# A change to a kernel

A Trainium2 kernel in Tile for eight cores. Each change is traced through the code before it is run; then its result is given, and at the end why.

## The inputs

From the reference program:

~~~python
D_MODEL = 2048
BATCH = 1
SEQ = 1024
DEPTH = 1
CHUNK = 64
Q_BLOCK = 128
N_MIXERS = 4
BRANCH = D_MODEL
EPS = 1e-6
NEG_INF = -1e30
DIFF_V_DIM = 256
DIFF_HEADS = BRANCH // DIFF_V_DIM
DIFF_QK_DIM = DIFF_V_DIM // 2
BAND_HEAD_DIM = 64
BAND_HEADS = BRANCH // BAND_HEAD_DIM
BAND_PAST_CHUNKS = 8
BAND_PAST = BAND_PAST_CHUNKS * CHUNK
BAND_LEN = BAND_PAST + CHUNK
REL_CLIP = 256
FOX_HEAD_DIM = 128
FOX_HEADS = BRANCH // FOX_HEAD_DIM
POOL_WINDOWS = (2, 4, 8, 16)
POOL_GROUP = BRANCH // len(POOL_WINDOWS)
kernel_name = "hybrid_interleaved_streaming_encoder"
_drawn_inputs = setup_float32
def setup_float32(seed: int = 0) -> dict:
    key = jax.random.key(0)
    ks = jax.random.split(key, 24)
    f32 = jnp.float32
    def nrm(k, shape, scale):
        return jax.random.normal(k, shape, f32) * scale
    D, W = D_MODEL, BRANCH
    return {
        "x": nrm(ks[0], (BATCH, SEQ, D), 1.0),
        "c": nrm(ks[1], (BATCH, D), 1.0),
        "ada_w": nrm(ks[2], (DEPTH, D, 3 * D), 0.5 * D ** -0.5),
        "ada_b": nrm(ks[3], (DEPTH, 3 * D), 0.02),
        "norm_pre": 1.0 + nrm(ks[4], (DEPTH, D), 0.05),
        "norm_post": 1.0 + nrm(ks[5], (DEPTH, D), 0.05),
        "diff_w_in": nrm(ks[6], (D, 4 * W), D ** -0.5),
        "diff_w_out": nrm(ks[7], (W, D), W ** -0.5),
        "diff_lambda_q1": nrm(ks[8], (DIFF_QK_DIM,), 0.1),
        "diff_lambda_k1": nrm(ks[9], (DIFF_QK_DIM,), 0.1),
        "diff_lambda_q2": nrm(ks[10], (DIFF_QK_DIM,), 0.1),
        "diff_lambda_k2": nrm(ks[11], (DIFF_QK_DIM,), 0.1),
        "diff_subln": 1.0 + nrm(ks[12], (DIFF_V_DIM,), 0.05),
        "band_w_in": nrm(ks[13], (D, 4 * W), D ** -0.5),
        "band_w_out": nrm(ks[14], (W, D), W ** -0.5),
        "band_rel_bias": nrm(ks[15], (BAND_HEADS, 2 * REL_CLIP + 1), 0.5),
        "fox_w_in": nrm(ks[16], (D, 4 * W + FOX_HEADS), D ** -0.5),
        "fox_w_out": nrm(ks[17], (W, D), W ** -0.5),
        "fox_forget_bias": 2.0 + nrm(ks[18], (FOX_HEADS,), 0.5),
        "pool_w_in": nrm(ks[19], (D, 2 * W), D ** -0.5),
        "pool_w_out": nrm(ks[20], (W, D), W ** -0.5),
        "pool_group_w": nrm(ks[21], (len(POOL_WINDOWS), POOL_GROUP, POOL_GROUP), POOL_GROUP ** -0.5),
        "pool_scale": 1.0 + nrm(ks[22], (W,), 0.1),
    }
def setup_float32(seed=0):
    import zlib
    import numpy as np
    out = dict(_drawn_inputs(seed))
    spreads = {}
    factors = {'norm_pre': 3.249,
     'norm_post': 3.669,
     'diff_lambda_q1': 6.293,
     'diff_lambda_k1': 8.0,
     'diff_lambda_q2': 6.444,
     'diff_lambda_k2': 5.28,
     'diff_subln': 4.149}
    for name, (base, spread) in spreads.items():
        noise = np.random.default_rng([zlib.crc32(name.encode()), seed]).standard_normal(out[name].shape)
        drawn = base * np.exp(spread * noise) if base else spread * noise
        out[name] = __import__('jax').numpy.asarray(drawn.astype(out[name].dtype))
    for name, factor in factors.items():
        out[name] = (out[name] * factor).astype(out[name].dtype)
    return out
def setup_inputs():
    return {k: jnp.asarray(v).astype(jnp.bfloat16) for k, v in setup_float32(0).items()}
~~~

## The kernel

This version passes the check below.

~~~python
from contextlib import ExitStack
import concourse.bass as bass
from concourse import mybir
ALL = [list(range(8))]
ACT = mybir.ActivationFunctionType
ALU = mybir.AluOpType
AX = mybir.AxisListType
BF = mybir.dt.bfloat16
F32 = mybir.dt.float32
D = 2048
S = 1024
KT = 16
EPS = 1e-6
LAMBDA_INIT = 0.8 - 0.6
QK_SCALE = 128 ** -0.5
def input_shard_spec():
    return {}
def kernel(tc, ins, outs):
    nc = tc.nc
    out = outs[0]
    x = ins["x"][0]
    ada_w = ins["ada_w"][0]
    ada_b = ins["ada_b"]
    w_in = ins["diff_w_in"]
    w_out = ins["diff_w_out"]
    with ExitStack() as ctx:
        const = ctx.enter_context(tc.sbuf_pool(name="const", bufs=1))
        big = ctx.enter_context(tc.sbuf_pool(name="big", bufs=1))
        wk = ctx.enter_context(tc.sbuf_pool(name="wk", bufs=2))
        st = ctx.enter_context(tc.sbuf_pool(name="st", bufs=4))
        early_ctx = ExitStack()
        early = early_ctx.enter_context(tc.sbuf_pool(name="early", bufs=1))
        ps_acc = ctx.enter_context(tc.psum_pool(name="ps_acc", bufs=2))
        ps_s = ctx.enter_context(tc.psum_pool(name="ps_s", bufs=2))
        ps_o = ctx.enter_context(tc.psum_pool(name="ps_o", bufs=2))
        def acc(shape, dt, name):
            return ps_acc.tile(shape, dt, name=name, tag="acc")
        def spb(shape, dt, name):
            return ps_s.tile(shape, dt, name=name, tag="sp")
        def ob(shape, dt, name):
            return ps_o.tile(shape, dt, name=name, tag="o")
        pid = nc.sync.partition_id()
        c0 = nc.sync.snap(pid * 256)
        r16 = nc.sync.snap(pid * 16)
        identf = const.tile([128, 128], F32, name="identf")
        nc.gpsimd.memset(identf[:], 0.0)
        nc.gpsimd.affine_select(
            out=identf[:], in_=identf[:], pattern=[[-1, 128]], compare_op=ALU.not_equal,
            fill=1.0, base=0, channel_multiplier=1)
        ident = const.tile([128, 128], BF, name="ident")
        nc.vector.tensor_copy(ident[:], identf[:])
        quad = const.tile([128, 128], F32, name="quad")
        nc.gpsimd.memset(quad[:], 0.0)
        for b in range(-96, 97, 32):
            nc.gpsimd.affine_select(
                out=quad[:], in_=quad[:], pattern=[[-1, 128]], compare_op=ALU.not_equal,
                fill=1.0, base=b, channel_multiplier=1)
        half = const.tile([128, 1], F32, name="half")
        nc.vector.memset(half[:], -0.5)
        mq = const.tile([1, 128], BF, name="mq")
        nc.vector.memset(mq[:], 0.0)
        nc.vector.memset(mq[:, 0:64], 1.0)
        mk = const.tile([1, 64], BF, name="mk")
        nc.vector.memset(mk[:], -1e30)
        ones = const.tile([1, 32], BF, name="ones")
        nc.vector.memset(ones[:], 1.0)
        cg = const.tile([32, 128], BF, name="cg")
        nc.sync.dma_start(out=cg[0:16, :], in_=ins["c"][0].rearrange("(a b) -> a b", b=128))
        nc.sync.dma_start(out=cg[16:32, :], in_=ins["norm_pre"][0].rearrange("(a b) -> a b", b=128))
        lqk = early.tile([128, 4, 128], BF, name="lqk")
        for i, nme in enumerate(("q1", "k1", "q2", "k2")):
            nc.scalar.dma_start(out=lqk[:, i, :],
                                in_=ins["diff_lambda_" + nme][:].unsqueeze(0).to_broadcast([128, 128]))
        gsub = const.tile([128, 256], BF, name="gsub")
        nc.scalar.dma_start(out=gsub[:], in_=ins["diff_subln"][:].unsqueeze(0).to_broadcast([128, 256]))
        xown = early.tile([128, D], BF, name="xown")
        nc.sync.dma_start(out=xown[:], in_=x.rearrange("(t r) c -> t r c", t=8)[:, bass.ds(r16, 16), :])
        ada = early.tile([128, KT, 2, 256], BF, name="ada")
        adag = early.tile([128, KT, 256], BF, name="adag")
        w_sb = big.tile([128, KT, 4, 256], BF, name="w_sb", tag="w_sb")
        aw = ada_w.rearrange("(kt p) n -> p kt n", p=128)
        ww = w_in.rearrange("(kt p) n -> p kt n", p=128)
        for k in range(0, KT, 4):
            for g in range(2):
                nc.sync.dma_start(out=ada[:, k:k + 4, g, :],
                                  in_=aw[:, k:k + 4, bass.ds(c0 + g * D, 256)])
        brow = const.tile([1, 3, 256], BF, name="brow")
        nc.sync.dma_start(out=brow[:], in_=ada_b.rearrange("o (g c) -> o g c", g=3)[:, :, bass.ds(c0, 256)])
        def load_w(g, fence):
            if fence is not None:
                nc.vector.tensor_copy(w_sb[0:1, 0, g, 0:1], fence)
            nc.sync.dma_start(out=w_sb[:, :, g, :], in_=ww[:, :, bass.ds(c0 + g * D, 256)])
        load_w(2, None)
        cgp = ob([128, 32], BF, "cgp")
        nc.tensor.transpose(cgp[:], cg[:], ident[0:32, 0:32])
        cgs = const.tile([128, 32], F32, name="cgs")
        nc.vector.tensor_copy(cgs[:], cgp[:])
        th = const.tile([128, KT], F32, name="th")
        nc.scalar.activation(th[:], cgs[:, 0:16], ACT.Tanh, scale=0.5)
        cact = const.tile([128, KT], BF, name="cact")
        nc.vector.tensor_scalar(th[:], th[:], 0.5, 0.5, ALU.mult, ALU.add)
        nc.vector.tensor_tensor(cact[:], th[:], cgs[:, 0:16], ALU.mult)
        hT = big.tile([128, 64, 16, KT], BF, name="hT")
        orecv = [big.tile([32, 8, 256], BF, name=f"orecv{b}") for b in range(4)]
        mall = const.tile([8, 512], BF, name="mall")
        gall = const.tile([1, 8, 256], BF, name="gall")
        HP = [(0, 1), (1, 2), (2, 4), (4, 8)]
        cc1 = ExitStack()
        cc = cc1.enter_context(tc.collective(
            replica_groups=ALL, shared_outs=[hT[:], mall[:], gall[:]] + [o[:] for o in orecv[0:3]],
            sems=2 + len(HP) + 3))
        sem_mod, sem_gate = cc.sems[0:2]
        sem_h = cc.sems[2:2 + len(HP)]
        sem_o = list(cc.sems[2 + len(HP):])
        mp = acc([1, 512], F32, "mp")
        for k in range(KT):
            nc.tensor.matmul(mp[:], lhsT=cact[:, k:k + 1], rhs=ada[:, k, :, :],
                             start=(k == 0), stop=(k == KT - 1))
        mrow = const.tile([1, 512], BF, name="mrow")
        nc.vector.tensor_tensor(mrow[:], mp[:], brow[:, 0:2, :].rearrange("p a b -> p (a b)"), ALU.add)
        n = cc.remote_dma_broadcast_einops(mall[:], mrow[:], remote_sem=sem_mod, repeat="R p c -> S (R p) c")
        cc.wait_inc(sem_mod, n, acquire=[mall[:]])
        ss = st.tile([128, 1], F32, name="ss")
        junk = early.tile([128, D], BF, name="junk")
        nc.scalar.activation(junk[:], xown[:], ACT.Square, scale=D ** -0.5, accum_out=ss[:])
        nc.vector.tensor_scalar(ss[:], ss[:], EPS, None, ALU.add)
        rs = st.tile([128, 1], F32, name="rs")
        nc.gpsimd.tensor_tensor(rs[:], ss[:], half[:], ALU.pow)
        xnf = early.tile([128, D], F32, name="xnf")
        nc.vector.tensor_scalar(xnf[:], xown[:], rs[:], None, ALU.mult)
        xp = []
        for q in range(2):
            tp = spb([128, 8, 128], F32, "tp")
            for kk in range(8):
                k = q * 8 + kk
                nc.tensor.transpose(tp[:, kk, :], xnf[:, k * 128:(k + 1) * 128], identf[:])
            xp.append(tp)
        modp = ob([128, 4, 8], BF, "modp")
        for j in range(4):
            nc.tensor.transpose(modp[:, j, :], mall[:, j * 128:(j + 1) * 128], ident[0:8, 0:8])
        acol = const.tile([128, 8, 2], F32, name="acol")
        bcol = const.tile([128, 8, 2], F32, name="bcol")
        nc.vector.tensor_copy(bcol[:], modp[:, 0:2, :].rearrange("p j r -> p r j"))
        nc.vector.tensor_scalar(acol[:], modp[:, 2:4, :].rearrange("p j r -> p r j"), 1.0, None, ALU.add)
        nc.vector.tensor_tensor(acol[:], acol[:], cgs[:, 16:32].rearrange("p (r j) -> p r j", j=2), ALU.mult)
        acol2 = acol[:].rearrange("p r j -> p (r j)")
        bcol2 = bcol[:].rearrange("p r j -> p (r j)")
        def send_h(i, ho):
            ta, tb = HP[i]
            tot = 0
            for t in range(ta, tb):
                tot += cc.remote_dma_broadcast_einops(
                    hT[:, t * 8:(t + 1) * 8].rearrange("p r j k -> p r (j k)"),
                    ho[:, t - ta].rearrange("p j k -> p (j k)"),
                    remote_sem=sem_h[i], repeat="R p c -> S p R c")
            cc.wait_inc(sem_h[i], tot, acquire=[hT[:, ta * 8:tb * 8]])
        def cols(c):
            return c.unsqueeze(1).to_broadcast([128, 32, c.shape[1]])
        hown01 = early.tile([128, 2, 16, KT], BF, name="hown01")
        hown23 = early.tile([128, 2, 16, KT], BF, name="hown23")
        hown47 = early.tile([128, 4, 16, KT], BF, name="hown47")
        for n01, ho in enumerate((hown01, hown23)):
            hm = early.tile([128, 32, KT], F32, name=f"hm{n01}")
            for q in range(2):
                nc.vector.tensor_tensor(
                    hm[:, :, q * 8:(q + 1) * 8],
                    xp[q][:, :, n01 * 32:(n01 + 1) * 32].rearrange("p k j -> p j k"),
                    cols(acol2[:, q * 8:(q + 1) * 8]), ALU.mult)
            nc.vector.tensor_tensor(ho[:].rearrange("p t j k -> p (t j) k"), hm[:], cols(bcol2), ALU.add)
            if n01 == 0:
                send_h(0, ho[:, 0:1])
                send_h(1, ho[:, 1:2])
        load_w(3, hown23[0:1, 0, 0, 0:1])
        send_h(2, hown23)
        for k in range(KT):
            src = xp[k // 8][:, k % 8, 64:128].rearrange("p (t j) -> p t j", j=16)
            nc.scalar.activation(hown47[:, :, :, k], src, ACT.Identity,
                                 scale=acol2[:, k:k + 1], bias=bcol2[:, k:k + 1])
            if k == 11:
                load_w(1, hown47[0:1, 0, 0, 0:1])
                load_w(0, hown47[0:1, 0, 0, 0:1])
        send_h(3, hown47)
        nc.sync.dma_start(out=adag[:], in_=aw[:, :, bass.ds(c0 + 2 * D, 256)])
        gpost = const.tile([128, 512], BF, name="gpost")
        for g in range(4):
            nc.sync.dma_start(out=gpost[g * 32:(g + 1) * 32, :],
                              in_=ins["norm_post"][:, g * 512:(g + 1) * 512].to_broadcast([32, 512]))
        xres = big.tile([128, 4, 512], BF, name="xres")
        for t in range(8):
            for g in range(4):
                p0 = g * 32 + (t % 2) * 16
                nc.sync.dma_start(
                    out=xres[p0:p0 + 16, t // 2, :],
                    in_=x[bass.ds(r16 + t * 128, 16), g * 512:(g + 1) * 512])
        lprod = early.tile([128, 2, 128], F32, name="lprod")
        lqk4 = lqk[:].rearrange("p (a b) c -> p a b c", b=2)
        nc.vector.tensor_tensor(lprod[:], lqk4[:, :, 0, :], lqk4[:, :, 1, :], ALU.mult)
        ls = const.tile([128, 2], F32, name="ls")
        nc.vector.reduce_sum(ls[:], lprod[:], axis=AX.X)
        le = const.tile([128, 2], F32, name="le")
        nc.scalar.activation(le[:], ls[:], ACT.Exp)
        neglam = const.tile([128, 1], F32, name="neglam")
        nc.vector.tensor_tensor(neglam[:], le[:, 1:2], le[:, 0:1], ALU.subtract)
        nc.vector.tensor_scalar(neglam[:], neglam[:], -LAMBDA_INIT, None, ALU.add)
        gs = const.tile([128, 256], BF, name="gs")
        nc.vector.tensor_scalar(gs[:], gsub[:], 0.5 * (1.0 - LAMBDA_INIT), None, ALU.mult)
        qkT = big.tile([128, 4, S], BF, name="qkT")
        v_sb = big.tile([128, 8, 256], BF, name="v_sb")
        zg = big.tile([128, 8, 256], BF, name="zg")
        def evac_v(t, p):
            nc.vector.tensor_copy(v_sb[:, t, :], p)
        def evac_z(t, p):
            tz = wk.tile([128, 256], F32, name="tz")
            nc.scalar.activation(tz[:], p, ACT.Tanh, scale=0.5)
            sz = wk.tile([128, 256], BF, name="sz")
            nc.vector.scalar_tensor_tensor(sz[:], tz[:], 1.0, p, ALU.add, ALU.mult)
            nc.gpsimd.tensor_tensor(zg[:, t, :], sz[:], gs[:], ALU.mult)
        def proj(t, ga, gb):
            p = acc([128, (gb - ga) * 256], F32, "pvz")
            for k in range(KT):
                nc.tensor.matmul(p[:], lhsT=hT[:, t * 8:(t + 1) * 8, :, k], rhs=w_sb[:, k, ga:gb, :],
                                 start=(k == 0), stop=(k == KT - 1))
            return p
        def proj_vz(t):
            p = proj(t, 2, 4)
            evac_v(t, p[:, 0:256])
            evac_z(t, p[:, 256:512])
        def proj_qk(b):
            for m in (0, 2, 1, 3):
                p = acc([128, 512], F32, "pqk")
                g, mm = divmod(m, 2)
                for k in range(KT):
                    nc.tensor.matmul(p[:], lhsT=w_sb[:, k, g, mm * 128:(mm + 1) * 128],
                                     rhs=hT[:, b * 32:(b + 1) * 32, :, k],
                                     start=(k == 0), stop=(k == KT - 1))
                nc.scalar.activation(qkT[:, m, b * 512:(b + 1) * 512], p[:], ACT.Copy,
                                     scale=QK_SCALE if g == 0 else 1.0)
        def scores(i):
            nk = (i + 1) * 128
            sums = st.tile([128, 2], F32, name="sums")
            mx = st.tile([128, 2], F32, name="mx")
            P = []
            for m in range(2):
                sp = spb([128, 1024], F32, "sp")
                for c in range(0, nk, 512):
                    w = min(512, nk - c)
                    last = c + w == nk
                    nc.tensor.matmul(sp[:, c:c + w], lhsT=qkT[:, m, i * 128:(i + 1) * 128],
                                     rhs=qkT[:, 2 + m, c:c + w], start=True, stop=not last)
                    if last:
                        nc.tensor.matmul(sp[:, nk - 64:nk], lhsT=mq[:], rhs=mk[:], start=False, stop=True)
                nc.vector.tensor_reduce(mx[:, m:m + 1], sp[:, 0:nk], axis=AX.X, op=ALU.max, negate=True)
                pm = wk.tile([128, S], BF, name=f"pm{m}")
                nc.scalar.activation(pm[:, 0:nk], sp[:, 0:nk], ACT.Exp, bias=mx[:, m:m + 1],
                                     accum_out=sums[:, m:m + 1])
                P.append(pm)
            return P, sums
        def attend(i, cc, P, sums):
            nk = (i + 1) * 128
            tot = st.tile([128, 2], F32, name="tot")
            nc.vector.reciprocal(tot[:], sums[:])
            nl = st.tile([128, 1], F32, name="nl")
            nc.vector.tensor_tensor(nl[:], tot[:, 1:2], neglam[:], ALU.mult)
            nc.vector.tensor_scalar(P[1][:, 0:nk], P[1][:, 0:nk], nl[:], None, ALU.mult)
            at = P[0]
            nc.vector.scalar_tensor_tensor(at[:, 0:nk], P[0][:, 0:nk], tot[:, 0:1], P[1][:, 0:nk],
                                           ALU.mult, ALU.add)
            atp = ob([128, S], BF, "atp")
            for kb in range(i + 1):
                nc.tensor.transpose(atp[:, kb * 128:(kb + 1) * 128], at[:, kb * 128:(kb + 1) * 128], ident[:])
            aT = wk.tile([128, S], BF, name="aT")
            nc.scalar.copy(aT[:, 0:nk], atp[:, 0:nk])
            op = ob([128, 256], F32, "op")
            for kb in range(i + 1):
                nc.tensor.matmul(op[:], lhsT=aT[:, kb * 128:(kb + 1) * 128], rhs=v_sb[:, kb, :],
                                 start=(kb == 0), stop=(kb == i))
            oss = st.tile([128, 1], F32, name="oss")
            junk2 = wk.tile([128, 256], BF, name="junk2", tag="jk")
            nc.scalar.activation(junk2[:], op[:], ACT.Square, scale=1.0 / 16, accum_out=oss[:])
            nc.vector.tensor_scalar(oss[:], oss[:], EPS, None, ALU.add)
            ors = st.tile([128, 1], F32, name="ors")
            nc.gpsimd.tensor_tensor(ors[:], oss[:], half[:], ALU.pow)
            og = wk.tile([128, 256], BF, name="og", bufs=4)
            nc.vector.scalar_tensor_tensor(og[:], op[:], ors[:], zg[:, i, :], ALU.mult, ALU.mult)
            b, t = divmod(i, 2)
            n = cc.remote_dma_broadcast_einops(orecv[b][t * 16:(t + 1) * 16, :, :], og[:], remote_sem=sem_o[b],
                                               rearrange="R (S j) c -> S j R c")
            if t == 1:
                cc.wait_inc(sem_o[b], 2 * n, acquire=[orecv[b][:]])
        G = const.tile([128, 512], BF, name="G")
        def gate():
            gp = acc([1, 256], F32, "gp")
            for k in range(KT):
                nc.tensor.matmul(gp[:], lhsT=cact[:, k:k + 1], rhs=adag[:, k, :],
                                 start=(k == 0), stop=(k == KT - 1))
            grow = const.tile([1, 256], BF, name="grow")
            nc.vector.tensor_tensor(grow[:], gp[:], brow[:, 2, :], ALU.add)
            n = cc.remote_dma_broadcast_einops(gall[:], grow[:], remote_sem=sem_gate, repeat="R p c -> S p R c")
            cc.wait_inc(sem_gate, n, acquire=[gall[:]])
        def gate2():
            gflat = gall[:].rearrange("p r c -> p (r c)")
            gb = acc([128, 512], F32, "gb")
            for g in range(4):
                nc.tensor.matmul(gb[g * 32:(g + 1) * 32, :], lhsT=ones[:],
                                 rhs=gflat[:, g * 512:(g + 1) * 512], start=True, stop=True,
                                 tile_position=(0, g * 32))
            nc.vector.tensor_tensor(G[:], gb[:], gpost[:], ALU.mult)
        def out_proj(b):
            orows = orecv[b][:].rearrange("p r c -> p (r c)")
            if b % 2 == 0:
                op = acc([128, KT, 32], BF, "orp")
                yp = acc([128, 512], F32, "yp")
            else:
                both = spb([128, 1024], F32, "both")
                yp = both[:, 0:512]
                op = both[:, 512:768].bitcast(BF).rearrange("p (k j) -> p k j", j=32)
            for k in range(KT):
                nc.tensor.transpose(op[:, k, :], orows[:, k * 128:(k + 1) * 128], ident[0:32, 0:32])
            oT = wk.tile([128, KT, 32], BF, name="oT")
            nc.vector.tensor_copy(oT[:], op[:])
            for k in range(KT):
                for g in range(4):
                    nc.tensor.matmul(yp[g * 32:(g + 1) * 32, :], lhsT=oT[:, k, :],
                                     rhs=wo[k // 4][:, k % 4, g * 512:(g + 1) * 512],
                                     start=(k == 0), stop=(k == KT - 1), tile_position=(0, g * 32))
            junk3 = wk.tile([128, 512], BF, name="junk3", tag="jk")
            yss = st.tile([128, 1], F32, name="yss")
            nc.scalar.activation(junk3[:], yp, ACT.Square, scale=D ** -0.5, accum_out=yss[:])
            yg = wk.tile([128, 512], F32, name="yg")
            nc.vector.tensor_tensor(yg[:], yp, G[:], ALU.mult)
            ssp = ob([128, 1], F32, "ssp")
            nc.tensor.matmul(ssp[:], lhsT=quad[:], rhs=yss[:], start=True, stop=True)
            yv = st.tile([128, 1], F32, name="yv")
            nc.vector.tensor_scalar(yv[:], ssp[:], EPS, None, ALU.add)
            yrs = st.tile([128, 1], F32, name="yrs")
            nc.gpsimd.tensor_tensor(yrs[:], yv[:], half[:], ALU.pow)
            fin = wk.tile([128, 512], BF, name="fin")
            nc.vector.scalar_tensor_tensor(fin[:], yg[:], yrs[:], xres[:, b, :], ALU.mult, ALU.add)
            n = cc.remote_dma_broadcast_einops(every[:, b], fin[:], remote_sem=sem_f[b],
                                               repeat="R p c -> S p R c")
            cc.wait_inc(sem_f[b], n, acquire=[every[:, b]])
            for g in range(4):
                for t in range(2):
                    r0 = b * 256 + t * 128
                    p0 = g * 32 + t * 16
                    nc.sync.dma_start(
                        out=out[0, r0:r0 + 128, g * 512:(g + 1) * 512].rearrange("(r j) c -> j r c", j=16),
                        in_=every[p0:p0 + 16, b, :, :])
        for g, ev in ((2, evac_v), (3, evac_z)):
            for t in range(2):
                ev(t, proj(t, g, g + 1)[:])
        proj_vz(2)
        proj_vz(3)
        proj_qk(0)
        gate()
        early_ctx.close()
        late = ctx.enter_context(tc.sbuf_pool(name="late", bufs=1, reuse_waits="tile"))
        wov = w_out.rearrange("(kt p) n -> p kt n", p=128)
        wo = []
        for k in range(0, KT, 4):
            wot = late.tile([128, 4, D], BF, name=f"wo{k}")
            nc.sync.dma_start(out=wot[:], in_=wov[:, k:k + 4, :])
            wo.append(wot)
        for i in range(4):
            attend(i, cc, *scores(i))
        proj_qk(1)
        gate2()
        proj_vz(4)
        s4 = scores(4)
        proj_vz(5)
        attend(4, cc, *s4)
        s5 = scores(5)
        proj_vz(6)
        attend(5, cc, *s5)
        s6 = scores(6)
        proj_vz(7)
        cc1.close()
        every = big.tile([128, 4, 8, 512], BF, name="every", tag="w_sb")
        with tc.collective(replica_groups=ALL, shared_outs=[orecv[3][:], every[:]], sems=5) as cc:
            sem_o.append(cc.sems[0])
            sem_f = cc.sems[1:5]
            attend(6, cc, *s6)
            attend(7, cc, *scores(7))
            for b in range(4):
                out_proj(b)
~~~

## The check

Each version is built for the chip and then run in the instruction-level simulator with its race detector on. The run must end, and the outputs must be finite and agree with the reference within bounds. A version can fail by a data race, a semaphore race, a deadlock, NaN or inf, wrong values, a read of memory that it has not written, or a refusal by the build. The simulator fills memory that was never written with NaN and refuses most reads of bytes that still belong to an earlier tile. Tile gives a tile its slot at its first write; tiles of one tag take their slots in the order in which the code first writes them, while other ready work may be reordered; a deadlock over slots is found when the kernel is built.

## Change 1, to the kernel above

~~~diff
--- before.py
+++ after.py
@@ -1,6 +1,7 @@
 from contextlib import ExitStack
 import concourse.bass as bass
 from concourse import mybir
+from concourse.libnrt import PhysicalAddress, get_dma_mask_from_physical, logical_to_physical_core_id
 ALL = [list(range(8))]
 ACT = mybir.ActivationFunctionType
 ALU = mybir.AluOpType
@@ -67,14 +68,10 @@
         cg = const.tile([32, 128], BF, name="cg")
         nc.sync.dma_start(out=cg[0:16, :], in_=ins["c"][0].rearrange("(a b) -> a b", b=128))
         nc.sync.dma_start(out=cg[16:32, :], in_=ins["norm_pre"][0].rearrange("(a b) -> a b", b=128))
-        lqk = early.tile([128, 4, 128], BF, name="lqk")
-        for i, nme in enumerate(("q1", "k1", "q2", "k2")):
-            nc.scalar.dma_start(out=lqk[:, i, :],
-                                in_=ins["diff_lambda_" + nme][:].unsqueeze(0).to_broadcast([128, 128]))
-        gsub = const.tile([128, 256], BF, name="gsub")
-        nc.scalar.dma_start(out=gsub[:], in_=ins["diff_subln"][:].unsqueeze(0).to_broadcast([128, 256]))
         xown = early.tile([128, D], BF, name="xown")
         nc.sync.dma_start(out=xown[:], in_=x.rearrange("(t r) c -> t r c", t=8)[:, bass.ds(r16, 16), :])
+        brow = const.tile([1, 3, 256], BF, name="brow")
+        nc.sync.dma_start(out=brow[:], in_=ada_b.rearrange("o (g c) -> o g c", g=3)[:, :, bass.ds(c0, 256)])
         ada = early.tile([128, KT, 2, 256], BF, name="ada")
         adag = early.tile([128, KT, 256], BF, name="adag")
         w_sb = big.tile([128, KT, 4, 256], BF, name="w_sb", tag="w_sb")
@@ -84,13 +81,17 @@
             for g in range(2):
                 nc.sync.dma_start(out=ada[:, k:k + 4, g, :],
                                   in_=aw[:, k:k + 4, bass.ds(c0 + g * D, 256)])
-        brow = const.tile([1, 3, 256], BF, name="brow")
-        nc.sync.dma_start(out=brow[:], in_=ada_b.rearrange("o (g c) -> o g c", g=3)[:, :, bass.ds(c0, 256)])
-        def load_w(g, fence):
+        def load_w(g, k0, k1, fence):
             if fence is not None:
-                nc.vector.tensor_copy(w_sb[0:1, 0, g, 0:1], fence)
-            nc.sync.dma_start(out=w_sb[:, :, g, :], in_=ww[:, :, bass.ds(c0 + g * D, 256)])
-        load_w(2, None)
+                nc.vector.tensor_copy(w_sb[0:1, k0, g, 0:1], fence)
+            nc.sync.dma_start(out=w_sb[:, k0:k1, g, :], in_=ww[:, k0:k1, bass.ds(c0 + g * D, 256)])
+        load_w(2, 0, KT, None)
+        load_w(3, 0, 8, None)
+        wz = const.tile([128, 512], BF, name="wz")
+        nc.vector.memset(wz[:], 0.0)
+        warm = spb([128, 512], F32, "warm")
+        for _ in range(13):
+            nc.tensor.matmul(warm[:], lhsT=wz[:, 0:128], rhs=wz[:], start=True, stop=True)
         cgp = ob([128, 32], BF, "cgp")
         nc.tensor.transpose(cgp[:], cg[:], ident[0:32, 0:32])
         cgs = const.tile([128, 32], F32, name="cgs")
@@ -113,11 +114,13 @@
         sem_h = cc.sems[2:2 + len(HP)]
         sem_o = list(cc.sems[2 + len(HP):])
         mp = acc([1, 512], F32, "mp")
+        nc.tensor.matmul(mp[:], lhsT=ones[:, 0:1], rhs=brow[:, 0:2, :], start=True, stop=False)
         for k in range(KT):
             nc.tensor.matmul(mp[:], lhsT=cact[:, k:k + 1], rhs=ada[:, k, :, :],
-                             start=(k == 0), stop=(k == KT - 1))
+                             start=False, stop=(k == KT - 1))
         mrow = const.tile([1, 512], BF, name="mrow")
-        nc.vector.tensor_tensor(mrow[:], mp[:], brow[:, 0:2, :].rearrange("p a b -> p (a b)"), ALU.add)
+        nc.vector.tensor_copy(mrow[:, 0:256], mp[:, 0:256])
+        nc.scalar.copy(mrow[:, 256:512], mp[:, 256:512])
         n = cc.remote_dma_broadcast_einops(mall[:], mrow[:], remote_sem=sem_mod, repeat="R p c -> S (R p) c")
         cc.wait_inc(sem_mod, n, acquire=[mall[:]])
         ss = st.tile([128, 1], F32, name="ss")
@@ -154,44 +157,48 @@
                     ho[:, t - ta].rearrange("p j k -> p (j k)"),
                     remote_sem=sem_h[i], repeat="R p c -> S p R c")
             cc.wait_inc(sem_h[i], tot, acquire=[hT[:, ta * 8:tb * 8]])
-        def cols(c):
-            return c.unsqueeze(1).to_broadcast([128, 32, c.shape[1]])
-        hown01 = early.tile([128, 2, 16, KT], BF, name="hown01")
-        hown23 = early.tile([128, 2, 16, KT], BF, name="hown23")
-        hown47 = early.tile([128, 4, 16, KT], BF, name="hown47")
-        for n01, ho in enumerate((hown01, hown23)):
-            hm = early.tile([128, 32, KT], F32, name=f"hm{n01}")
+        def cols(c, n):
+            return c.unsqueeze(1).to_broadcast([128, n, c.shape[1]])
+        hown = []
+        for i, (ta, tb) in enumerate(HP[0:3]):
+            n = (tb - ta) * 16
+            ho = early.tile([128, tb - ta, 16, KT], BF, name=f"hown{i}")
+            hm = early.tile([128, n, KT], F32, name=f"hm{i}")
             for q in range(2):
                 nc.vector.tensor_tensor(
                     hm[:, :, q * 8:(q + 1) * 8],
-                    xp[q][:, :, n01 * 32:(n01 + 1) * 32].rearrange("p k j -> p j k"),
-                    cols(acol2[:, q * 8:(q + 1) * 8]), ALU.mult)
-            nc.vector.tensor_tensor(ho[:].rearrange("p t j k -> p (t j) k"), hm[:], cols(bcol2), ALU.add)
-            if n01 == 0:
-                send_h(0, ho[:, 0:1])
-                send_h(1, ho[:, 1:2])
-        load_w(3, hown23[0:1, 0, 0, 0:1])
-        send_h(2, hown23)
+                    xp[q][:, :, ta * 16:tb * 16].rearrange("p k j -> p j k"),
+                    cols(acol2[:, q * 8:(q + 1) * 8], n), ALU.mult)
+            nc.vector.tensor_tensor(ho[:].rearrange("p t j k -> p (t j) k"), hm[:], cols(bcol2, n), ALU.add)
+            send_h(i, ho)
+            if i == 0:
+                load_w(3, 8, KT, hm[0:1, 0, 0:1])
+        load_w(1, 0, KT, ho[0:1, 0, 0, 0:1])
+        load_w(0, 0, KT, ho[0:1, 0, 0, 0:1])
+        hown47 = early.tile([128, 4, 16, KT], BF, name="hown47")
         for k in range(KT):
             src = xp[k // 8][:, k % 8, 64:128].rearrange("p (t j) -> p t j", j=16)
             nc.scalar.activation(hown47[:, :, :, k], src, ACT.Identity,
                                  scale=acol2[:, k:k + 1], bias=bcol2[:, k:k + 1])
-            if k == 11:
-                load_w(1, hown47[0:1, 0, 0, 0:1])
-                load_w(0, hown47[0:1, 0, 0, 0:1])
         send_h(3, hown47)
+        lqk = early.tile([128, 4, 128], BF, name="lqk")
+        for i, nme in enumerate(("q1", "k1", "q2", "k2")):
+            nc.sync.dma_start(out=lqk[:, i, :],
+                              in_=ins["diff_lambda_" + nme][:].unsqueeze(0).to_broadcast([128, 128]))
+        gsub = const.tile([128, 256], BF, name="gsub")
+        nc.sync.dma_start(out=gsub[:], in_=ins["diff_subln"][:].unsqueeze(0).to_broadcast([128, 256]))
         nc.sync.dma_start(out=adag[:], in_=aw[:, :, bass.ds(c0 + 2 * D, 256)])
         gpost = const.tile([128, 512], BF, name="gpost")
         for g in range(4):
             nc.sync.dma_start(out=gpost[g * 32:(g + 1) * 32, :],
                               in_=ins["norm_post"][:, g * 512:(g + 1) * 512].to_broadcast([32, 512]))
         xres = big.tile([128, 4, 512], BF, name="xres")
-        for t in range(8):
-            for g in range(4):
-                p0 = g * 32 + (t % 2) * 16
+        for g in range(4):
+            for t in range(2):
+                p0 = g * 32 + t * 16
                 nc.sync.dma_start(
-                    out=xres[p0:p0 + 16, t // 2, :],
-                    in_=x[bass.ds(r16 + t * 128, 16), g * 512:(g + 1) * 512])
+                    out=xres[p0:p0 + 16, :, :],
+                    in_=x.rearrange("(b t r) c -> t r b c", b=4, t=2)[t, bass.ds(r16, 16), :, g * 512:(g + 1) * 512])
         lprod = early.tile([128, 2, 128], F32, name="lprod")
         lqk4 = lqk[:].rearrange("p (a b) c -> p a b c", b=2)
         nc.vector.tensor_tensor(lprod[:], lqk4[:, :, 0, :], lqk4[:, :, 1, :], ALU.mult)
@@ -305,7 +312,7 @@
                                  rhs=gflat[:, g * 512:(g + 1) * 512], start=True, stop=True,
                                  tile_position=(0, g * 32))
             nc.vector.tensor_tensor(G[:], gb[:], gpost[:], ALU.mult)
-        def out_proj(b):
+        def out_body(b):
             orows = orecv[b][:].rearrange("p r c -> p (r c)")
             if b % 2 == 0:
                 op = acc([128, KT, 32], BF, "orp")
@@ -323,6 +330,8 @@
                     nc.tensor.matmul(yp[g * 32:(g + 1) * 32, :], lhsT=oT[:, k, :],
                                      rhs=wo[k // 4][:, k % 4, g * 512:(g + 1) * 512],
                                      start=(k == 0), stop=(k == KT - 1), tile_position=(0, g * 32))
+            return yp
+        def out_norm(b, yp):
             junk3 = wk.tile([128, 512], BF, name="junk3", tag="jk")
             yss = st.tile([128, 1], F32, name="yss")
             nc.scalar.activation(junk3[:], yp, ACT.Square, scale=D ** -0.5, accum_out=yss[:])
@@ -334,11 +343,24 @@
             nc.vector.tensor_scalar(yv[:], ssp[:], EPS, None, ALU.add)
             yrs = st.tile([128, 1], F32, name="yrs")
             nc.gpsimd.tensor_tensor(yrs[:], yv[:], half[:], ALU.pow)
-            fin = wk.tile([128, 512], BF, name="fin")
-            nc.vector.scalar_tensor_tensor(fin[:], yg[:], yrs[:], xres[:, b, :], ALU.mult, ALU.add)
-            n = cc.remote_dma_broadcast_einops(every[:, b], fin[:], remote_sem=sem_f[b],
-                                               repeat="R p c -> S p R c")
-            cc.wait_inc(sem_f[b], n, acquire=[every[:, b]])
+            fin = every[:, b, 0, :]
+            nc.vector.scalar_tensor_tensor(fin, yg[:], yrs[:], xres[:, b, :], ALU.mult, ALU.add)
+        def to_rank0(bs):
+            for arm in tc.SwitchCoreId([mybir.EngineType.Pool, mybir.EngineType.SP], n=512):
+                rank = arm.logical % 8
+                if rank == 0:
+                    for b in bs:
+                        cc.wait_inc(sem_f[b], arrivals, acquire=[every[:, b]])
+                        write_out(b)
+                else:
+                    node = arm.node_id_4
+                    dst = logical_to_physical_core_id(arm.logical - rank, node)
+                    pa = PhysicalAddress.from_phys(dst, node_id=node)
+                    mask = get_dma_mask_from_physical(arm.pa.phys, dst)
+                    for b in bs:
+                        cc.remote_dma(every[:, b, rank, :], every[:, b, 0, :], remote_sem=sem_f[b],
+                                      pid=pa.pnc, routing_id=pa.rid, dma_engine_mask=mask)
+        def write_out(b):
             for g in range(4):
                 for t in range(2):
                     r0 = b * 256 + t * 128
@@ -346,6 +368,9 @@
                     nc.sync.dma_start(
                         out=out[0, r0:r0 + 128, g * 512:(g + 1) * 512].rearrange("(r j) c -> j r c", j=16),
                         in_=every[p0:p0 + 16, b, :, :])
+        arrivals = sum(
+            bin(get_dma_mask_from_physical(logical_to_physical_core_id(r, 0), logical_to_physical_core_id(0, 0))).count("1")
+            for r in range(1, 8))
         for g, ev in ((2, evac_v), (3, evac_z)):
             for t in range(2):
                 ev(t, proj(t, g, g + 1)[:])
@@ -381,5 +406,14 @@
             sem_f = cc.sems[1:5]
             attend(6, cc, *s6)
             attend(7, cc, *scores(7))
-            for b in range(4):
-                out_proj(b)
+            y0 = out_body(0)
+            out_norm(0, y0)
+            y1 = out_body(1)
+            out_norm(1, y1)
+            y2 = out_body(2)
+            to_rank0((0, 1))
+            out_norm(2, y2)
+            y3 = out_body(3)
+            to_rank0((2,))
+            out_norm(3, y3)
+            to_rank0((3,))
~~~

### Trace

1. The diff, hunk by hunk.
- Import of `PhysicalAddress`, `get_dma_mask_from_physical`, `logical_to_physical_core_id`.
- `lqk` and `gsub` loads move after `send_h(3, hown47)` and go to `nc.sync`; the `brow` load moves ahead of `ada`.
- `load_w` gains `k0, k1`; half of group 3 is loaded early. New `wz` (const) and `warm` (tag "sp") with 13 matmuls.
- `mp` takes `brow` through a K=1 matmul; `mrow` is copied out in halves by Vector and Scalar.
- The `hown`/`hm` tiles are split per `HP` entry 0 to 2; `load_w(1)` and `load_w(0)` move.
- `xres` loads become 8 DMAs.
- `out_proj` splits into `out_body`, `out_norm` and `write_out`; `fin` becomes `every[:, b, 0, :]`.
- `to_rank0` replaces the broadcast of `every`; `sem_f[b]` is now waited for only on rank 0, with `arrivals`.
- The tail interleaves these pieces.

2. Moved loads. `lqk` is first read by `lprod`, `gsub` by `gs`; both reads stand after the new places. `brow` is loaded before the `mp` matmul. Every read still has its writer ahead of it under the same name.

3. `load_w`. At i=0, `load_w(3, 8, KT, hm[0:1, 0, 0:1])` copies one element into `w_sb[0:1, 8, 3, 0:1]`, shapes [1,1] to [1,1], fp32 cast to bf16 by Vector. The following DMA covers k 8..15 and overwrites that element, so Tile orders it after the copy. After the loop `ho` is the tile of i=2, [128,2,16,16], and `ho[0:1, 0, 0, 0:1]` is [1,1]. All four groups are fully loaded: 2 whole, 3 as 0..8 plus 8..16, 1 and 0 whole. `proj(t, 3, 4)` reads k 0..15 of group 3 and so depends on both loads.

4. `warm`. Is `wz` written before use? `nc.vector.memset(wz[:], 0.0)` precedes. The output is 512 fp32, one bank; each matmul has `start=True`. The tag "sp" has 2 slots of 2 banks: warm takes one, tp0 the other, tp1 waits for warm's release. Warm's last accessor is matmul 13, which depends on nothing later, so no slot cycle forms. PSUM is 2 acc + 4 sp + 2 o = 8 banks as before.

5. `mp`. `ones[:, 0:1]` is [1,1] bf16 set to 1.0, `brow[:, 0:2, :]` is [1,512]. This matmul has `start=True, stop=False`, then k=0..15 run with `start=False`. By the Trainium skill's PSUM page the first clears the bits of the bank × quadrant and sets them on the columns it writes, so the next ones add. The 512 columns are all covered. Issue order on TensorE is completion order by its page. The sum equals the earlier add, with fp32 accumulation.
The halves of `mrow` are read by Vector and Scalar out of one bank and quadrant, which the PSUM page names as a collision if simultaneous. Both accesses are to the one tensor `mp`, and Tile serialises same-bank pairs of engines within a tensor. Both outputs are bf16 in SBUF, which is legal. Suspicion closed.

6. The `hown` loop. i=0: ta=0, tb=1, n=16, `xp[q][:, :, 0:16]` as [128,16,8], `cols` [128,16,8], hm [128,16,16]. i=1: columns 16:32. i=2: ta=2, tb=4, n=32, columns 32:64. `hown47` takes 64:128. `send_h(i, ho)` indexes `ho[:, t - ta]`: 0; 0; 0 and 1. Increments on `sem_h[0..2]` remain one broadcast, one, and two, each against its own `tot`. Reassigning `n` here hits no later stale use, since later users assign it anew. Names `hown0..2` and `hm0..2` are distinct, so bufs=1 does not chain them.

7. Space. Per partition early had hown01 1024 + hown23 1024 + hm 2 × 2048 = 6144 bytes; now 512+512+1024 + 1024+1024+2048 = 6144. Const grows by `wz` 1024; wk loses `fin` 2 × 1024. The late peak therefore falls by 1024 bytes. No overflow.

8. `xres`. `"(b t r) c -> t r b c"` with b=4, t=2, r=128 gives row b*256 + t*128 + r. The slice [t, r16:r16+16, :, 512 columns] is [16,4,512], as is `xres[p0:p0+16, :, :]`. Old row for tile 2b+t is r16 + (2b+t)*128, the same. Eight pieces of 16 partitions cover 128.

9. PSUM slots in the tail. `out_body(0)` takes both acc slots, `out_norm(0)` reads yp; `out_body(1)` takes sp. `out_body(2)` takes acc slots again after norm 0 is written; its yp lives to `out_norm(2)`. `out_body(3)` takes sp after norm 1. No tile is needed while its release stands later in code. `yp` is handed over as before: the tile for even b, an AP for odd b.

10. `fin = every[:, b, 0, :]`. Every core puts its own result in its slot 0. Does a remote write hit the slot being read? Remote destinations are `every[:, b, rank, :]` with rank 1..7, on rank 0 only. Slot 0 is written by the local Vector alone. On rank 0 slots 0..7 are thus full, and `write_out` maps slot r to rows r*16+j, matching `r16 = pid * 16`. On the other ranks slots 1..7 are neither written nor read. Is rank 0's memory free of `w_sb` when a write arrives? `every` is still in `shared_outs` of the second collective, as in the old broadcast. Whether a local write into a shared output without `acquire` is accepted is in unseen builder code.

11. Semaphores. `sem_f[b]` on rank 0 gets one `remote_dma` per sender per b. `arrivals` sums the set bits of seven masks, and the sender uses the mask from `arm.pa.phys` to `dst`. If a remote DMA adds one per engine in its mask, count and wait agree; that rule lies in the library, and the Trainium skill does state that each participating engine posts +1 for its share, though for a plain DMA. Each b has its own semaphore, so no increments of different b mix. The removed waits on other ranks go with removed increments.

12. Could the switch deadlock? `to_rank0((0, 1))` on rank 0 holds Pool and/or SP until ranks 1..7 send b=0 and 1. Those sends need their own `out_norm(0)` and `out_norm(1)`, whose Pool `pow` stands before the switch and whose inputs need `orecv[0]`, `orecv[1]` and, through `G`, `gall`. Rank 0 sent its parts of those before as well. Then b=2 follows `out_norm(2)`, and b=3 the last. Every sender's need lies ahead of the matching wait on the common order, so no cycle.

13. Inside the arms, Pool issues remote DMAs and SP the stores, the two engines named. `write_out` and `arrivals` are defined before the first call; `cc`, `sem_f` and `every` resolve at call time to the second collective. In the non-zero arm the source is written by Vector before, which Tile sees as a read after write.

14. Output on ranks 1..7: `write_out` runs only for rank 0, where earlier every core wrote all of `out`. If each core's `out` were compared, seven would stay unwritten, which would show as NaN. The code prints no rule on which core's output is read; the name `to_rank0` fits rank 0's. This remains open.

15. Weighing. No fault is certain from the printed lines. The riskiest new access is the remote write into `every[:, b, rank, :]`, closed by distinct slots and by `cc.wait_inc(sem_f[b], arrivals, acquire=[every[:, b]])` ahead of `write_out`. Remaining risks are outputs unwritten on other cores, then the arrival count. The forecast is a pass.

Verdict before the run: it passes the check (chance of passing: 69 in 100).

### Result

The version passed the check.

## Why change 1 passed

A near version read memory that it had not written, or went out of bounds:

~~~text
concourse.bass_interp.WorkerFailure: Worker process crashed during simulation: 2 (exit code 1), 3 (exit code 1), 4 (exit code 1), 5 (exit code 1), 6 (exit code 1), 7 (exit code 1), 8 (exit code 1)
Worker 2 raised RuntimeError: Attempt to read data for sbuf tensor every_1024 (id: 148) accessed memory that's potentially conflicting with
- w_sb_168 (line 77, id: 18)
(The other workers' errors are in this exception's `raised`, and on stderr.)
~~~

From that version to this one:

~~~diff
--- before.py
+++ after.py
@@ -347,9 +347,10 @@
             nc.vector.scalar_tensor_tensor(fin, yg[:], yrs[:], xres[:, b, :], ALU.mult, ALU.add)
         def to_rank0(bs):
-            for arm in tc.SwitchCoreId([mybir.EngineType.Pool], n=512):
+            for arm in tc.SwitchCoreId([mybir.EngineType.Pool, mybir.EngineType.SP], n=512):
                 rank = arm.logical % 8
                 if rank == 0:
                     for b in bs:
                         cc.wait_inc(sem_f[b], arrivals, acquire=[every[:, b]])
+                        write_out(b)
                 else:
                     node = arm.node_id_4
@@ -360,12 +361,12 @@
                         cc.remote_dma(every[:, b, rank, :], every[:, b, 0, :], remote_sem=sem_f[b],
                                       pid=pa.pnc, routing_id=pa.rid, dma_engine_mask=mask)
-            for b in bs:
-                for g in range(4):
-                    for t in range(2):
-                        r0 = b * 256 + t * 128
-                        p0 = g * 32 + t * 16
-                        nc.sync.dma_start(
-                            out=out[0, r0:r0 + 128, g * 512:(g + 1) * 512].rearrange("(r j) c -> j r c", j=16),
-                            in_=every[p0:p0 + 16, b, :, :])
+        def write_out(b):
+            for g in range(4):
+                for t in range(2):
+                    r0 = b * 256 + t * 128
+                    p0 = g * 32 + t * 16
+                    nc.sync.dma_start(
+                        out=out[0, r0:r0 + 128, g * 512:(g + 1) * 512].rearrange("(r j) c -> j r c", j=16),
+                        in_=every[p0:p0 + 16, b, :, :])
         arrivals = sum(
             bin(get_dma_mask_from_physical(logical_to_physical_core_id(r, 0), logical_to_physical_core_id(0, 0))).count("1")
~~~

The risky spot is the read `in_=every[p0:p0 + 16, b, :, :]`. It takes all eight slots of `every`, which shares tag `w_sb` with the projection weights.

On ranks 1..7 only slot 0 is filled, by `fin = every[:, b, 0, :]`. The seven `cc.remote_dma(every[:, b, rank, :], ...)` pushes go to rank 0 alone. Slots 1..7 on the other ranks still hold the earlier tile's bytes. What keeps the version right is `write_out(b)` standing under `if rank == 0:`, after `cc.wait_inc(sem_f[b], arrivals, acquire=[every[:, b]])`. That call only declares the count; the stores wait because they read the acquired buffer.

The near version ran the same stores after the switch, on every rank. The message names workers 2 to 8, seven of them, likely ranks 1..7 counted from 1, and a read of `every_1024` over `w_sb_168`. A dependent after the join waits for the largest count of any arm, but the padded count puts no data in slots 1..7. Adding SP to the switch's engines goes with the move, since `write_out` issues on `nc.sync`.

The rule, that most reads of bytes still owned by an earlier tile are refused, comes from the check and the message.

On a chip. No chip run of this version is shown, and a pass in the simulator leaves that open.

The trace in hindsight. The forecast was right. Step 10 decided it: on other ranks slots 1..7 "are neither written nor read"; step 14 adds that `write_out` runs only for rank 0. Step 15 did not name that guard as the closing line, only the count and the slots.

Step 12 is false about Pool in "holds Pool and/or SP until ranks 1..7 send": this `cc.wait_inc` executes nothing and holds no engine; inside the switch it is the accesses to `every[:, b]`, here the SP stores, that wait, so SP can stand at a store while Pool is not held. Its no-cycle conclusion stands.

Step 10's doubt about a local write into a shared output, step 11's count and step 14's doubt about outputs on the other cores rested on left-out library or checker code; the pass settles all three for this check.

To carry over. When a broadcast to all cores becomes a push to one core, check that every later read of the slots that the push fills runs only on the core that receives them; a wait or a padded count after the join does not fill them on the others.
